# A change to a kernel

A Trainium2 kernel in raw Bass. Each change is traced through the code before it is run; then its result is given, and at the end why.

## The inputs

From the reference program:

~~~python
D_MODEL = 2048
BATCH = 1
SEQ = 256
DEPTH = 1
MIX_WIDTH = D_MODEL
ATTN_WIDTH = MIX_WIDTH // 2
CONV_WIDTH = MIX_WIDTH - ATTN_WIDTH
N_HEADS = 8
HEAD_DIM = ATTN_WIDTH // N_HEADS
QK_DIM = HEAD_DIM // 2
CONV_K = 3
D_FF = ((8 * D_MODEL + 3 * 256 - 1) // (3 * 256)) * 256
N_BUCKETS = 32
MAX_DISTANCE = 128
Q_BLOCK = 128
NORM_EPS = 1e-6
SUBLN_EPS = 1e-5
IN_COLS = 3 * ATTN_WIDTH + 3 * CONV_WIDTH
N_META = 16
HEAD_DIM_2 = 64
RWKV_HEADS = 16
RWKV_WIDTH = RWKV_HEADS * HEAD_DIM_2
FOX_HEADS = 16
FOX_WIDTH = FOX_HEADS * HEAD_DIM_2
DECAY_LORA = 96
AAA_LORA = 96
GATE_LORA = 256
D_FF_2 = -(-8 * D_MODEL // (3 * 256)) * 256
RMS_EPS = 1e-6
GN_EPS = 64e-5
ATTN_SCALE = HEAD_DIM_2 ** -0.5
RWKV_SPLITS = (RWKV_WIDTH, 2 * RWKV_WIDTH, 3 * RWKV_WIDTH,
               3 * RWKV_WIDTH + DECAY_LORA, 3 * RWKV_WIDTH + DECAY_LORA + AAA_LORA)
RWKV_COLS = 3 * RWKV_WIDTH + DECAY_LORA + AAA_LORA + GATE_LORA
FOX_SPLITS = (FOX_WIDTH, 2 * FOX_WIDTH, 3 * FOX_WIDTH)
def setup_inputs(seed=0):
    out = dict(first_inputs(seed))
    for name, value in second_inputs(seed + 1).items():
        if name != "x":
            out[name + "_2"] = value
    return out
def setup_inputs(seed=0):
    import zlib
    import numpy as np
    out = dict(_drawn_inputs(seed))
    spreads = {}
    factors = {'lambda_q1': 3.548,
     'lambda_q2': 56.63,
     'norm1_g_2': 2.999,
     'rwkv_w2_2': 8.0,
     'rwkv_a0_2': 7.363,
     'rwkv_k_k_2': 64.0,
     'rwkv_k_a_2': 5.288,
     'rwkv_gn_w_2': 30.381,
     'rwkv_gn_b_2': 64.0,
     'fox_q_norm_g_2': 8.0,
     'fox_k_norm_g_2': 8.0,
     'norm2_g_2': 8.0}
    for name, (base, spread) in spreads.items():
        noise = np.random.default_rng([zlib.crc32(name.encode()), seed]).standard_normal(out[name].shape)
        drawn = base * np.exp(spread * noise) if base else spread * noise
        out[name] = __import__('jax').numpy.asarray(drawn.astype(out[name].dtype))
    for name, factor in factors.items():
        out[name] = (out[name] * factor).astype(out[name].dtype)
    return out
~~~

## The kernel

This version passes the check below. Parts that the changes do not touch are left out, as marked.

~~~python
import itertools
import math
from contextlib import ExitStack
import numpy as np
import concourse.bass as bass
from concourse import mybir
P = 128
D = 2048
SEQ = 256
META = 16
TOK = META + SEQ
KT = D // P
FF = 5632
FT = FF // P
HEADS = 8
# ... lines 16 to 20 left out
CT = 1024 // P
LANES = 16
# ... lines 23 to 27 left out
GATE0 = RWKV_COLS + 3 * 1024 + LANES
# ... lines 29 to 34 left out
MASKED = -1e30
# ... lines 36 to 41 left out
ALU = mybir.AluOpType
ACT = mybir.ActivationFunctionType
AX = mybir.AxisListType.X
def constants():
# ... lines 46 to 51 stand in the diff
    s, t = p[:, None], p[None, :]
    parts["gram_mask"] = np.concatenate([s < t, s <= t], axis=1)
    i, j = p[:, None] % BLOCK, np.arange(BLOCK)[None, :]
    parts["upper8"] = (i < j) & (i // 8 == j // 8)
# ... lines 56 to 59 left out
    parts["joins"] = np.concatenate(joins, axis=1)
    parts["ident_blocks"] = i == j
    parts["room"] = np.zeros((P, 640))
    parts["chunk_starts"] = np.ones((P, META + 2 * P + 3))
# ... lines 64 to 75 stand in the diff
    n = np.maximum(dist, 0)
    exact = BUCKETS // 2
    nf = np.maximum(n, exact).astype(np.float32)
    large = exact + (np.log(nf / np.float32(exact)) / np.float32(math.log(MAX_DIST / exact))
                     * np.float32(BUCKETS - exact)).astype(np.int32)
    bucket = np.where(n < exact, n, np.minimum(large, BUCKETS - 1))
    hot = np.zeros((P, dist.size))
    hot[bucket, np.arange(dist.size)] = 1
    parts["bucket_hot"] = hot
    parts["line_mask"] = np.tile(np.where(dist >= 0, 0.0, MASKED), (P, 1))
    at, out = {}, []
    n = 0
    for name, a in parts.items():
        at[name] = (n, n + a.shape[1])
        out.append(a.astype(np.float32))
        n += a.shape[1]
    return np.concatenate(out, axis=1), at
class Order:
    def __init__(self, sem, steps):
        self.sem, self.steps, self.next = sem, {s: n + 1 for n, s in enumerate(steps)}, 0
        assert len(self.steps) == len(steps)
    def did(self, step):
        self.next += 1
        assert self.steps[step] == self.next, (step, self.steps[step], self.next)
        return self.sem, 1
    def after(self, step):
        return self.sem, self.steps[step]
# ... lines 103 to 111 left out
def transformer_pair_kernel(nc, a, out, table_at):
    ctx = ExitStack()
    with ctx:
        sb = lambda name, shape, dt=F32: ctx.enter_context(nc.sbuf_tensor(name, shape, dt))
        sem = lambda name: ctx.enter_context(nc.semaphore(name))
# ... lines 117 to 119 left out
        act = sb("act", [P, 2, KT, TOK], F32R)
        act_hi, act_lo = act[:, 0], act[:, 1]
        res = sb("res", [P, KT, TOK])
        n_tab = max(e for n, (b, e) in table_at.items() if n not in ("bucket_hot", "line_mask"))
        tab = sb("tab", [P, n_tab])
        T = {n: tab[:, b:e] for n, (b, e) in table_at.items() if e <= n_tab}
# ... lines 126 to 128 left out
        ones = sb("ones", [P, P])
# ... lines 130 to 141 left out
        psum = ctx.enter_context(nc.psum_tensor("psum", [P, 8, 512], F32))
        def area(at, *shape):
            n = int(np.prod(shape))
            v = arena[:, at:at + n]
            if len(shape) == 2:
                v = v.rearrange("p (a b) -> p a b", b=shape[1])
            elif len(shape) == 3:
                v = v.rearrange("p (a b c) -> p a b c", b=shape[1], c=shape[2])
# ... lines 150 to 155 stand in the diff
                                        ACT.Copy)
        def root_hi(rows, n):
            nc.scalar.activation(root[0:LANES, 0:n], rows, ACT.Sqrt)
            return nc.scalar.activation(rows, rows, ACT.Sqrt)
        def root_lo(rows, n):
            return nc.vector.tensor_tensor(root[32:32 + LANES, 0:n], rows, root[0:LANES, 0:n].bitcast(F32),
# ... lines 162 to 171 left out
        X = slice(META, TOK)
# ... lines 173 to 190 left out
        full = range(0, KT, UNIT_K)
# ... lines 192 to 223 left out
        L["lora"].extra = [cols(w_in2, k, GATE0 - LANES, 0, 64) for k in full]
# ... lines 225 to 262 left out
        def unit_hi(lin, i, s, halves=range(2)):
# ... lines 264 to 269 left out
            for h in halves:
                nc.scalar.activation(w_hi[:, s % 2, 2 * h:2 * h + 2, 0:wd],
                                     w_raw[:, s % RAW, 2 * h:2 * h + 2, 0:wd],
                                     ACT.Copy).then_inc(hi_ready, 1)
# ... lines 274 to 293 left out
        def unit_mm(lin, i, s, tiles, k0, tok, start, stop, first_of_bank=None, back=3, bank_wait={},
# ... lines 295 to 297 left out
            def begin(m, place):
                if start and place is not None and place >= 0:
                    wait(pe, acc_free, lin.t0 + lin.tiles * i + place - back)
                    if m in bank_wait:
                        pe.wait_ge(*bank_wait[m])
# ... lines 303 to 374 left out
        def stream_pe(lin, tok, hooks={}, widths=(P,) * 4, ks=None, made=0, bank_wait={}, by_k=None,
# ... lines 376 to 379 left out
            def body(i):
                tok = R_TOK if r_tiles(lin, i) else all_tok
                ntok = 512 if lin in wide else tok.stop - tok.start
                for s in range(n):
# ... lines 384 to 388 left out
                    bank = first_bank(lin, i, g)
# ... lines 390 to 395 left out
                    unit_mm(lin, i, s, tiles, k0, tok, k == 0, k == size - 1, back=7 if apart else 3,
                            mid=mid.get((i, s) if isinstance(i, int) else None, {}),
                            bank_wait=bank_wait.get((i, s) if isinstance(i, int) else None, {}),
# ... lines 399 to 429 left out
        def side_hi(first, lin, u, n):
# ... lines 431 to 436 left out
            nc.scalar.activation(side_view(w_hi, u % 2, 4 * n, 4), side_view(w_raw, u % RAW, 4 * n, 4),
                                 ACT.Copy).then_inc(hi_ready if n % 2 else side_hi_ready, 1)
# ... lines 439 to 522 left out
        def down_act(lin, act_base):
            def body(i, slot):
# ... lines 525 to 530 left out
                nc.scalar.activation(act_hi[:, 4 * slot:4 * slot + 4, X], hid[:, bass.ds(4 * i, 4), :],
                                     ACT.Copy).then_inc(act_hi_ready, 1)
# ... lines 533 to 553 left out
        def rows_unit(slot, x0, banks, first, last, b_done, mid=None):
            pe = nc.tensor
            for b in range(2):
                half = slice(META + b * P, META + (b + 1) * P)
# ... lines 558 to 594 left out
        def rows_pe(lin, lo_base):
            pe = nc.tensor
            def body(i, slot):
# ... lines 598 to 600 left out
                for s in range(4):
# ... lines 602 to 606 left out
                    for b in range(2):
                        out_rows = psum[:, 2 * s + b, :]
                        half = slice(META + b * P, META + (b + 1) * P)
                        for k in range(UNIT_K):
                            w1, w0 = w_hi[:, s % 2, k], w_lo[:, s % 2, k]
                            x1, x0 = act_hi[:, 4 * slot + k, half], act_lo[:, 4 * slot + k, half]
# ... lines 613 to 657 left out
        SQ = area(14400, KT, TOK)
        sq_done, sums_done, mean_done, var_done, inv_done, rstd_done = (
            sem(n) for n in ("sq_done", "sums_done", "mean_done", "var_done", "inv_done", "rstd_done"))
        NORM = {n: q for q, n in enumerate(("pre", "fpre", "n1", "n2"))}
        sum_sq = sb("sum_sq", [P, TOK])
        def norm_inv(name, tok, bank=4):
            n = tok.stop - tok.start
            def f():
                nc.vector.wait_ge(mean_done, NORM[name] + 1)
                nc.vector.tensor_scalar(inv[:, tok], psum[:, bank, 0:n], 1.0 / D, RMS_EPS,
                                        ALU.mult, ALU.add).then_inc(var_done, 1)
                nc.vector.wait_ge(var_done, NORM[name] + 1)
                nc.vector.reciprocal(inv[:, tok], inv[:, tok]).then_inc(inv_done, 1)
            return f
        def norm_rstd(name, tok):
            def f():
                nc.scalar.wait_ge(inv_done, NORM[name] + 1)
                nc.scalar.activation(rstd[:, tok], inv[:, tok], ACT.Sqrt).then_inc(rstd_done, 1)
            return f
        ACT_BASE, LO_BASE, at, at_lo = {}, {}, 0, 0
        for n in ("w_in", "w_out", "ffn", "down", "rkv", "branch", "w_o", "ffn2", "down2"):
            ACT_BASE[n], LO_BASE[n] = at, at_lo
            at += L[n].iters if n.startswith("down") else KT
            at_lo += L[n].iters if n.startswith("down") else KT
# ... lines 682 to 693 left out
        def part_hi(name, src, k, tok, gain=None):
            if k % 4 == 0:
                parts_free(name, k)
            nc.scalar.activation(act_hi[:, k, tok], src, ACT.Copy,
# ... lines 698 to 720 left out
        n_part = area(3 * KT * SEQ + 3 * SEQ, 4, TOK)
        row_sq, row_sum, row_std = small[:, 24:32], small[:, 60:62], small[:, 62:64]
        NORM_BANK = 3
        (post_rows, post_sq, post_total, post_std, post_rstd, scaled_act, scaled_dve, post_turned,
         post_added, group_sq, group_half, group_sum) = (sem(n) for n in (
             "post_rows", "post_sq", "post_total", "post_std", "post_rstd", "scaled_by_act", "scaled_by_dve",
             "post_turned", "post_added", "group_sq", "group_half", "group_sum"))
        class GroupNorm:
            def __init__(self, nth, tok, squares=None, parts=None, bank=4):
                self.nth, self.tok, self.bank = nth, tok, bank
                self.squares, self.parts = (SQ, n_part) if squares is None else (squares, parts)
            def group_square(self, g):
                nc.scalar.activation(self.squares[:, 4 * g:4 * g + 4, 0:self.tok.stop - self.tok.start],
# ... lines 734 to 751 stand in the diff
                self.q, self.lin, self.gain = q, lin, gain
                self.nxt, self.gain_next, self.tok, self.norm = nxt, gain_next, tok, norm
            def rows(self, g, b):
                return psum[:, post_banks(g)[b], :]
# ... lines 756 to 775 left out
            def scale_act(self, g, b):
                nc.scalar.wait_ge(post_rstd, 2 * self.q + b + 1)
                nc.scalar.activation(f_rows[:, b, UNIT_C * g:UNIT_C * (g + 1)], self.rows(g, b), ACT.Copy,
# ... lines 779 to 784 left out
            def turned(self, k):
                bank = (7, 0, 1, 2, 3, 0, 1, 2)[k // 2] - (k == 1)
                return psum[:, bank, SEQ * (k % 2):SEQ * (k % 2) + SEQ]
            def turn(self, *ks):
                pe, q = nc.tensor, self.q
                for k in ks:
# ... lines 791 to 799 left out
                    for b in range(2):
                        mm = pe.transpose(self.turned(k)[:, b * P:(b + 1) * P],
                                          f_rows[:, b, k * P:(k + 1) * P], ident)
                    mm.then_inc(post_turned, 1)
            def pe_hooks(self):
                return {0: [lambda: self.turn(*range(6))], 1: [lambda: self.turn(*range(6, 12))],
                        2: [lambda: self.turn(*range(12, KT))]}
            def add(self, k):
                nc.vector.wait_ge(post_turned, 16 * self.q + (k + 1 if k < 2 else k // 2 * 2 + 2))
                nc.vector.scalar_tensor_tensor(out=res[:, k, X], in0=self.turned(k), scalar=self.gain(k),
                                               in1=res[:, k, X], op0=ALU.mult, op1=ALU.add) \
                    .then_inc(post_added, 1)
            def hi(self, *ks):
                for k in ks:
                    nc.scalar.wait_ge(post_added, 16 * self.q + k + 1)
                    part_hi(self.nxt, res[:, k, self.tok], k, self.tok, self.gain_next(k))
            def lo(self, k):
                part_lo(self.nxt, res[:, k, self.tok], k, self.tok, self.gain_next(k))
            def act_end(self):
                half = lambda s, h: unit_hi(L[self.nxt], 0, s, [h])
# ... lines 820 to 831 left out
                half(1, 0)
                self.hi(4)
                half(1, 1)
                self.hi(5, 6, 7)
                half(2, 0)
                self.hi(8)
                half(2, 1)
# ... lines 839 to 841 left out
                half(3, 0)
                self.hi(12)
                half(3, 1)
# ... lines 845 to 853 left out
            def dve_end(self):
# ... lines 855 to 863 left out
                for k in range(1, KT):
# ... lines 865 to 872 left out
                self.lo(KT - 1)
            def norm_inv(self):
                norm_inv(self.norm, self.tok, NORM_BANK)()
                nc.vector.wait_ge(rstd_done, NORM[self.norm] + 1)
            def bank_wait(self):
                return {NORM_BANK: (var_done, NORM[self.norm] + 1)}
        x_in = area(0, 2, D)
        meta_in = area(2 * D, D)
        line_tab = area(3 * D, 2, SEQ + P - 1)
        rows_in = area(3 * D + 800, 2, P)
        bias_in = area(3 * D + 800 + 256, HEADS)
        s_x = [sem(f"x_loaded{g}") for g in range(4)]
        s_meta, s_ident, s_tab, s_line, s_lam = (
            sem(n) for n in ("meta_loaded", "ident_loaded", "tables_loaded", "line_tables_loaded",
                             "lambda_loaded"))
        s_rows = [sem("rows_loaded0"), sem("rows_loaded1")]
# ... lines 889 to 900 stand in the diff
        ROWS = ([("norm_mix_pre", 0, G_PRE), ("norm_mix_post", 0, G_POST), ("norm_ffn_pre", 0, G_FPRE),
                 ("norm_ffn_post", 0, G_FPOST), ("conv_norm_gain", 0, G_CONV), ("conv_w", 0, W_CONV),
                 ("subln_gain", 0, G_SUBLN)]
                + [("norm1_g_2", 1, G_N1), ("norm2_g_2", 1, G_N2), ("rwkv_a0_2", 1, V_A0),
                   ("rwkv_k_k_2", 1, V_KK), ("rwkv_k_a_2", 1, V_KA), ("rwkv_r_k_2", 1, V_RK),
# ... lines 906 to 912 stand in the diff
                c = slice(512 * g, 512 * g + 512)
                sp.dma_start(x_in[:, :, c], x[:, :, c]).then_inc(s_x[g], 16)
            lin = L["w_in"]
            quarter(0)
            quarter(1)
            for u in range(4):
                sp.dma_start(w_raw[:, u], lin.units[u](0)).then_inc(raw_ready[u], 16)
# ... lines 920 to 922 left out
        def rows_load(eng, group):
            eng.wait_ge(cleared, 1)
            n = 0
            for name, g, r in ROWS:
# ... lines 927 to 937 left out
                eng.dma_start(rows_in[r:r + v.shape[0], g, 0:v.shape[1]], v).then_inc(s_rows[g], 16)
# ... lines 939 to 942 left out
            for r, c0, rows_n, width in ((MU_RKV, 0, 24, P), (MU_W, 3072, 1, LORA),
                                         (MU_A, 3072 + LORA, 1, LORA), (MU_G, 3072 + 2 * LORA, 2, P)):
                eng.dma_start(rows_in[r:r + rows_n, 1, 0:width],
# ... lines 946 to 948 left out
            for r, name in ((G_FQ, "fox_q_norm_g_2"), (G_FK, "fox_k_norm_g_2")):
                for h in range(2):
                    eng.dma_start(rows_in[r:r + 1, 1, h * RHD:(h + 1) * RHD], a[name]) \
                        .then_inc(s_rows[1], 16)
                    n += 1
            return n
        ROWS0 = sum(g == 0 for name, g, r in ROWS)
# ... lines 956 to 961 stand in the diff
            sp.dma_start(bias_in[0:BUCKETS, :], a["rel_bias"]).then_inc(s_line, 16)
            for n, name in enumerate(("lambda_q1", "lambda_k1", "lambda_q2", "lambda_k2")):
                sp.dma_start(lam_in[:, n, :], a[name].broadcast_to([P, QK])).then_inc(s_lam, 16)
        lines = area(3 * D + 800 + 256 + 8, HEADS, SEQ + P - 1)
        def start_pe_x(g):
# ... lines 967 to 973 stand in the diff
                if g:
# ... lines 975 to 983 stand in the diff
                pe.transpose(psum[:, 0, 0:P], rows_in[:, 0], ident).then_inc(*start_pe.did("vec0"))
        def start_pe_vec1():
            pe = nc.tensor
# ... lines 987 to 993 stand in the diff
                pe.wait_ge(*start_dve.after("bias_parts"))
                pe.wait_ge(acc_free, L["w_in"].t0 + 8)
            for h in (2 * n, 2 * n + 1):
                if h >= 2:
                    pe.wait_ge(*start_dve.after(("line", h - 2)))
                pe.matmul(psum[:, 6 + h % 2, 0:SEQ + P], bias_r[:, h:h + 1].broadcast_to([2 * BUCKETS, P]),
                          hot_r, start=True, stop=True) \
                    .then_inc(*start_pe.did(("line", h)))
        def start_act_x(g):
# ... lines 1003 to 1009 stand in the diff
            for k in range(4 * g, 4 * g + 4):
                if k % 2 == 0:
                    s.wait_ge(*start_dve.after(("x", k)))
                else:
                    s.wait_ge(*start_act.after(("x", k)))
                part_hi("w_in", res[:, k, X], k, X, va(G_PRE + k))
                if k in (0, 3):
                    unit_hi(L["w_in"], 0, 0, [k // 3])
        def start_act_lambda():
            nc.scalar.wait_ge(*start_dve.after("l_sum"))
            nc.scalar.activation(lam[:, 2:4], lam[:, 0:2], ACT.Exp).then_inc(*start_act.did("exp_lambda"))
        def start_dve_clear():
            v = nc.vector
            v.memset(rows_in, 0.0).then_inc(cleared, 1)
            v.memset(ones[:, :], 1.0)
            v.memset(lam[:, 7:8], RMS_EPS)
        def start_dve_x(g):
# ... lines 1027 to 1033 stand in the diff
            for k in range(4 * g, 4 * g + 4):
                part_lo("w_in", res[:, k, X], k, X, va(G_PRE + k))
                if k in (0, 3):
# ... lines 1037 to 1044 stand in the diff
            v.wait_ge(*start_dve.after("l_mul"))
            v.tensor_reduce(lam[:, 0:2], lam_in[:, 0::2], AX, ALU.add) \
                .then_inc(*start_dve.did("l_sum"))
            v.tensor_scalar(lam[:, 5:6], va(G_SUBLN), 1.0 - LAMBDA_INIT, None, ALU.mult) \
                .then_inc(*start_dve.did("subln"))
# ... lines 1050 to 1054 left out
            v.tensor_copy(bias_r[0:BUCKETS, :], bias_in[0:BUCKETS, :]).then_inc(*start_dve.did("bias_hi"))
            v.wait_ge(*start_dve.after("bias_hi"))
            v.tensor_tensor(bias_r[BUCKETS:2 * BUCKETS, :], bias_in[0:BUCKETS, :],
                            bias_r[0:BUCKETS].bitcast(F32), ALU.subtract) \
                .then_inc(*start_dve.did("bias_parts"))
# ... lines 1060 to 1071 left out
        q_t, k_t, v_t, gb_t, gc_t, hc_t = (proj[:, CT * n:CT * (n + 1)] for n in range(6))
# ... lines 1073 to 1077 left out
        H = HEADS
# ... lines 1079 to 1081 left out
        for i in range(H + 2):
            at_pe_steps += [("scores", i)] * (i < H) + [("o", i - 2)] * (i >= 2) + [("wt", i - 1)] * (1 <= i <= H)
            at_act_steps += [("o", i - 2), ("osq", i - 2)] * (i >= 2) + [("wt", i - 1)] * (1 <= i <= H)
            at_act_steps += [("exp", i)] * (i < H)
            if i < H:
# ... lines 1087 to 1089 left out
        at_pe_steps += ["osum"] + [("spread", h) for h in range(H)] + ["csum"]
# ... lines 1091 to 1096 left out
        at_pe = Order(sem("attn_pe"), at_pe_steps)
        at_act = Order(sem("attn_act"), at_act_steps)
        at_dve = Order(sem("attn_dve"), at_dve_steps)
        conv_z = sem("conv_z")
        mx, sums, rs = small[:, 0:8], small[:, 8:16], small[:, 16:24]
        rows_sm = small2[0:H, 0:SEQ]
        CONV_DST = [gc_t, hc_t, gb_t]
        n_side_conv = L["conv"].iters
        def mixer_pe(side):
            pe = nc.tensor
            pe.wait_ge(*start_dve.after(("line", H - 1)))
            side(4)
            pe.wait_ge(proj_done, L["w_in"].iters)
            for n in range(4):
                for j in range(4):
                    b, h = divmod(4 * n + j, H)
                    mm = pe.transpose(psum[:, n, j * P:(j + 1) * P], v_t[:, h, b * P:(b + 1) * P], ident)
                mm.then_inc(*at_pe.did(("v", n)))
            side(2)
            for i in range(H + 2):
                if i < H:
# ... lines 1118 to 1121 left out
                    for b in range(2):
                        for c in range(2):
                            r = slice(c * QK, (c + 1) * QK)
                            n = P * (b + 1)
                            mm = pe.matmul(psum[:, 2 * (i % 2) + c, P * b:P * b + n],
                                           q_t[r, i, b * P:(b + 1) * P], k_t[r, i, 0:n],
# ... lines 1128 to 1140 left out
                if 1 <= i <= H:
# ... lines 1142 to 1145 left out
                    pe.transpose(wt[:, 0:P], w[:, 0:P], ident)
                    pe.transpose(wt[:, P:2 * P], w[:, P:2 * P], ident)
                    pe.transpose(wt[:, 2 * P:3 * P], w[:, 2 * P:3 * P], ident) \
                        .then_inc(*at_pe.did(("wt", h)))
# ... lines 1150 to 1156 stand in the diff
            pe.wait_ge(*at_act.after("orstd"))
            for h in range(H):
                if h >= 4:
                    pe.wait_ge(*at_dve.after(("a", h - 4)))
                pe.matmul(psum[:, 2 + h % 4, 0:SEQ], ident[0:H, h:h + 1].broadcast_to([H, P]),
# ... lines 1162 to 1165 left out
        def mixer_conv_sum():
            pe = nc.tensor
            for j in (0, 2, 4, 6, 7):
# ... lines 1169 to 1172 left out
                mm = pe.matmul(psum[:, 5, 0:SEQ], ones[:, :], gc_t[:, j], start=j == 0, stop=j == CT - 1)
            mm.then_inc(*at_pe.did("csum"))
        def mixer_act(side):
            s = nc.scalar
            side(4)
            for n in range(4):
                s.wait_ge(*at_pe.after(("v", n)))
                s.activation(v_tok[:, n // 2, (n % 2) * 512:(n % 2 + 1) * 512], psum[:, n, :],
                             ACT.Copy).then_inc(*at_act.did(("v", n)))
            side(2)
            for i in range(H + 2):
                if i >= 2:
                    h = i - 2
                    s.wait_ge(*at_pe.after(("o", h)))
                    s.activation(q_t[:, h], psum[:, 5, 0:SEQ], ACT.Copy) \
                        .then_inc(*at_act.did(("o", h)))
                    s.activation(k_t[:, h], psum[:, 5, 0:SEQ], ACT.Square) \
                        .then_inc(*at_act.did(("osq", h)))
                if 1 <= i <= H:
                    h = i - 1
                    s.wait_ge(*at_pe.after(("wt", h)))
                    s.activation(wt_buf[:, h % 2], psum[:, 4, 0:384], ACT.Copy) \
                        .then_inc(*at_act.did(("wt", h)))
                if i < H:
# ... lines 1197 to 1208 left out
                side({0: 7, H - 1: 9, H: 6, H + 1: 4}.get(i, 13))
            table(ACT.Sqrt)
            for j in range(CT):
                s.wait_ge(conv_z, j + 1)
                s.activation(gc_t[:, j], hc_t[:, j], ACT.Copy, scale=va(W_CONV + 2 * CT + j)) \
# ... lines 1214 to 1222 left out
            def c_hi(j):
                s.wait_ge(*at_dve.after(("c", j)))
                s.activation(act_hi[:, CT + j, X], hc_t[:, j], ACT.Copy).then_inc(act_hi_ready, 1)
# ... lines 1226 to 1228 left out
            for j in range(CT):
# ... lines 1230 to 1232 left out
                s.activation(act_hi[:, j, X], v_t[:, j], ACT.Copy).then_inc(act_hi_ready, 1)
# ... lines 1234 to 1242 left out
        def mixer_dve(side):
            v = nc.vector
            side(6)
            for i in range(H + 1):
                if i < H:
# ... lines 1248 to 1293 left out
                    side({0: 6, H - 1: 8}.get(i, 12))
# ... lines 1295 to 1374 left out
        def part_lo_n(name, src, k, nth):
            nc.vector.wait_ge(act_hi_ready, ACT_BASE[name] + nth + 1)
# ... lines 1377 to 1418 left out
        def place(*shape):
            nonlocal at0
            v = area(at0, *shape)
            at0 += int(np.prod(shape))
# ... lines 1423 to 1452 left out
        rows_kk = small2[0:LANES]
# ... lines 1454 to 1489 left out
        rd, ra, rp = (Order(sem(n), s) for n, s in (("rwkv_dve", rw_dve_steps), ("rwkv_act", rw_act_steps),
# ... lines 1491 to 1506 left out
        def rwkv_pool():
# ... lines 1508 to 1524 left out
            g.dma_start(f_bias[32:32 + LANES, :], a["fox_f_bias_2"].rearrange("a h -> h a")) \
                .then_inc(fox_bias_loaded, 16)
            g.wait_ge(post_added, 2 * KT)
# ... lines 1528 to 1549 left out
        def blocks_of(bank, nq):
            return psum[:, bank, 0:BLOCK * nq].rearrange("p (q t) -> p q t", q=nq)
        PRO_SLOTS, STEP_SLOTS = 20, 31
        def rwkv_pe(side):
            pe = nc.tensor
# ... lines 1555 to 1561 stand in the diff
                else:
                    mm.then_inc(kk_used, 1)
            def front(j):
                b = j % 2
# ... lines 1566 to 1579 left out
            for j in range(8):
                side(4)
                pe.wait_ge(*rd.after(("rk", j)))
                pe.matmul(psum[:, 0, 0:TOK], T["head_sum"], diff[:, 0], start=True, stop=True) \
# ... lines 1584 to 1587 left out
                for n, src in enumerate((bh[:, c1], kh[:, c1], zt(16 + j)[:, c1], zt(16 + j)[:, PIECES[2]])):
                    pe.transpose(psum[:, 1, n * P:(n + 1) * P], src, ident)
                hs = [slice(h * RHD, (h + 1) * RHD) for h in range(2)]
                for n, src in enumerate((bh[:, 0:META], kh[:, 0:META], zt(16 + j)[:, 0:META])):
                    for h in range(2):
                        mm = pe.matmul(psum[mh[h], 2, n * RHD:(n + 1) * RHD], src[hs[h]],
                                       ident[hs[h], hs[h]], start=True, stop=True)
# ... lines 1595 to 1623 left out
                def product(bank, l, r_, step, nq=5):
                    for q in range(nq):
                        for b in range(4 if q < 4 else 2):
                            mm = pe.matmul(psum[rows32(b), bank, cols32(q)], l[rows32(b), q], r_[rows32(b), q],
# ... lines 1628 to 1748 left out
                side(2 if j < 7 else 1)
                pe.wait_ge(*rd.after(("ys", j)))
                pe.matmul(psum[:, 3, 0:SEQ], T["head_center"], ys, start=True, stop=True) \
                    .then_inc(*rp.did(("yc", j)))
# ... lines 1753 to 1759 stand in the diff
            pe.wait_ge(*rd.after("ylo"))
            for j in range(8):
                b, g2 = j % 2, gate_w[j % 4]
                pe.wait_ge(loaded_g2[j % 4], 16 * (j // 4 + 1))
# ... lines 1764 to 1776 left out
        def shifted(n):
# ... lines 1778 to 1783 left out
            nc.scalar.activation(shifts[n % 3][0:rows], z[0:rows, n, 0:TOK], ACT.Copy,
# ... lines 1785 to 1799 left out
        def lerps(f, i, s):
            some = lambda ns: [lambda n=n: f(n) for n in ns]
            t = 4 * (i - 1)
            at = lambda s: s if i == 6 else (i, s)
            return {at(s): some(range(t, t + 3)), at(4): some([t + 3])}
# ... lines 1805 to 1809 left out
        def rwkv_act(side):
# ... lines 1811 to 1835 left out
            for j in range(8):
# ... lines 1837 to 1845 left out
                def decay(dst, at, sign):
                    scale = sign * DECAY_SCALE
                    s.activation(dst[:, 0:META], ld_meta[:, at:at + META], ACT.Exp, scale=scale)
                    s.activation(dst[:, META:TOK].rearrange("p (c t) -> p c t", c=2),
                                 ld_chunks[:, :, at:at + P], ACT.Exp, scale=scale)
# ... lines 1851 to 1861 left out
                s.activation(toks.rearrange("p a b -> p (a b)"), psum[:, 1, :], ACT.Copy)
                for h in range(2):
                    ins = s.activation(tokm[mh[h]].rearrange("p a b -> p (a b)"),
                                       psum[mh[h], 2, 0:3 * RHD], ACT.Copy)
                ins.then_inc(*ra.did(("toks", j)))
                side(6)
                def copy(dst, src):
                    return s.activation(dst, src, ACT.Copy)
                def evac(step, of, dst, bank, nq=5):
                    s.wait_ge(*of)
                    copy(dst, blocks_of(bank, nq)).then_inc(*ra.did((step, j)))
# ... lines 1873 to 2168 left out
        fd, fa, fp = (Order(sem(n), s) for n, s in (("fox_dve", fd_steps), ("fox_act", fa_steps),
# ... lines 2170 to 2190 left out
        def fox_dve(side):
# ... lines 2192 to 2211 left out
            ins.then_inc(*fd.did("zeros"))
            v.wait_ge(*fd.after("zeros"))
            v.memset(qn[0][C_ROW[0]:C_ROW[0] + 1], 1.0)
            v.memset(qn[1][C_ROW[1]:C_ROW[1] + 1], 1.0).then_inc(*fd.did("ones"))
# ... lines 2216 to 2272 left out
        def fox_pool():
            g = nc.gpsimd
            g.wait_ge(*fd.after("ones"))
# ... lines 2276 to 2287 left out
        def fox_act(side):
# ... lines 2289 to 2311 left out
            def weights(j):
                s.wait_ge(*fp.after(("wt", j)))
                s.activation(fwt, psum[:, 0:2, 0:384], ACT.Copy)
                s.activation(fwm[0:META], psum[0:META, 3, :].rearrange("p (h t) -> p h t", h=2),
                             ACT.Copy).then_inc(*fa.did(("wt", j)))
            def outs(j):
                s.wait_ge(*fp.after(("o", j)))
                s.activation(fq[:, j, X], psum[:, 2, 0:SEQ], ACT.Copy).then_inc(*fa.did(("o", j)))
# ... lines 2320 to 2351 left out
        def fox_pe(side):
# ... lines 2353 to 2373 left out
            for j in range(8):
                for n, rows in enumerate((slice(0, 32), qk_rows[1])):
                    at = 14 - 2 * j
# ... lines 2377 to 2460 left out
        merged = area(FOX_AT + 8 * TOK, KT, SEQ)
# ... lines 2462 to 2482 left out
        def branch_evac(i, g):
# ... lines 2484 to 2486 left out
            for m in range(4):
# ... lines 2488 to 2491 left out
                v.tensor_tensor(dst, psum[:, b:b + 1, 0:SEQ], gate_tiles[KT * g + 4 * i + m], ALU.mult) \
# ... lines 2493 to 2497 left out
        def add_evac(i, g):
            lin, v = L["w_o"], nc.vector
            for m in range(4):
                wait_tile(lin, i, g, m)
                t, b = res[:, bass.ds(4 * i + m, 1), X], first_bank(lin, i, g) + m
                v.tensor_tensor(t, psum[:, b:b + 1, 0:SEQ], t, ALU.add).then_inc(acc_free, 1)
        y_out = area(14400, 2, D)
        res_blocks = area(14400, KT, SEQ)
# ... lines 2506 to 2508 left out
        def block_turn(g):
            c = slice(4 * g, 4 * g + 4)
            for k in range(4 * g, 4 * g + 4):
                ins = nc.vector.transpose(res_blocks[:, k], res[:, k, X])
            ins.then_inc(blocks_done, 1)
        def blocks_store():
            nc.gpsimd.wait_ge(blocks_done, 4)
            rows_at = res_dram.rearrange("(c i) (k a j) -> a i k c j", i=BLOCK, k=KT, j=BLOCK)
            for q in range(4):
                part = res_blocks[BLOCK * q:BLOCK * (q + 1)].rearrange("p k (c j) -> p k c j", j=BLOCK)
                for k in range(KT):
                    nc.gpsimd.dma_start(rows_at[q][:, k], part[:, k]).then_inc(blocks_out, 16)
        def rows_load_back():
            nc.gpsimd.wait_ge(blocks_out, 16 * 4 * KT)
# ... lines 2523 to 2537 left out
        PRE_BANK = 7
        pre = GroupNorm(0, X, bank=PRE_BANK)
        LAST_MEAN = 3
        last_norm = GroupNorm(3, X, area(6144, KT, SEQ), area(6144 + KT * SEQ, 4, SEQ), LAST_MEAN)
# ... lines 2542 to 2548 left out
        def _(sp):
# ... lines 2550 to 2565 left out
        def _(pe):
            start_pe_x(0)
            start_pe_x(1)
            stream_pe(L["w_in"], X, both(
# ... lines 2570 to 2576 stand in the diff
            rows_out_pe(L["w_out"], parts_wait("w_out"), mixer_conv_sum)
            stream_pe(L["ffn"], X, p.pe_hooks(), by_k=LO_BASE["ffn"], mid={(0, 4): {2: p.group_mean}},
                      bank_wait={(0, 4): p.bank_wait()})
            p = posts[1]
            down_pe(L["down"], LO_BASE["down"])
            stream_pe(L["rkv"], ALL, p.pe_hooks(), by_k=LO_BASE["rkv"], mid={(1, 0): {2: p.group_mean}},
                      bank_wait={(1, 0): p.bank_wait()})
# ... lines 2584 to 2590 left out
            stream_pe(L["ffn2"], X, both(parts_wait("ffn2"), {4: [last_norm.group_mean]}),
                      bank_wait={(0, 4): {LAST_MEAN: (var_done, NORM["n2"] + 1)}})
            rows_pe(L["down2"], LO_BASE["down2"])
        @block.scalar
        def _(act):
            rows_load(act, 0)
            start_act_x(0)
            stream_act(L["w_in"], {1: [lambda: start_act_x(1)],
                                   2: [lambda: pre.group_square(0), lambda: pre.group_square(1),
                                       lambda: start_act_x(2)],
                                   3: [lambda: start_act_x(3)],
                                   4: [lambda: pre.group_square(2), lambda: pre.group_square(3)],
                                   (1, 2): [norm_rstd("pre", X), start_act_lambda]}, made=1)
# ... lines 2604 to 2629 left out
            for k in range(KT):
# ... lines 2631 to 2636 left out
            for k in range(KT):
# ... lines 2638 to 2641 left out
                part_hi("ffn2", res[:, k, X], k, X, vb(G_N2 + k))
# ... lines 2643 to 2647 left out
        def _(v):
# ... lines 2649 to 2651 left out
            def to_proj(i, g):
                if isinstance(i, int) and i == 0:
                    unit_lo(lin, 1, 1)
                    start_dve_vec1()
                    norm_inv("pre", X, PRE_BANK)()
                    v.wait_ge(rstd_done, NORM["pre"] + 1)
# ... lines 2658 to 2662 left out
            stream_dve(lin, to_proj, both(
                {1: [lambda: start_dve_x(1)],
                 2: [lambda: pre.group_part(0), lambda: start_dve_x(2), lambda: pre.group_part(1)],
                 3: [lambda: start_dve_x(3)],
                 4: [lambda: pre.group_part(2), lambda: pre.group_part(3)]},
                {at: [lambda n=n: start_dve_lines(n)] for n, at in enumerate(((2, 2), (2, 3), (2, 4), (3, 1)))}),
# ... lines 2669 to 2706 left out
            for k in range(8, KT):
# ... lines 2708 to 2714 left out
            for k in range(8, KT):
# ... lines 2716 to 2726 left out
            def ffn2_take(i, g):
                if isinstance(i, int) and i == 0 and g == 0:
                    unit_lo(L["ffn2"], 0, 5)
                    norm_inv("n2", X, LAST_MEAN)()
                    v.wait_ge(rstd_done, NORM["n2"] + 1)
# ... lines 2732 to 2777 left out
~~~

## The check

Each version is built for the chip and then run in the instruction-level simulator with its race detector on. The run must end, and the outputs must be finite and agree with the reference within bounds. A version can fail by a data race, a semaphore race, a deadlock, NaN or inf, wrong values, a read of memory that it has not written, or a refusal by the build. The simulator fills memory that was never written with NaN and refuses most reads of bytes that still belong to an earlier tile.

## Change 1, to the kernel above

~~~diff
--- before.py
+++ after.py
@@ -46,6 +46,12 @@
     p = np.arange(P)
     parts = {}
     parts["ident"] = np.eye(P)
+    sel = np.zeros((P, 46))
+    sel[:64, 14], sel[64:, 15] = 1, 1
+    parts["half_to_row"] = sel
+    sel = np.zeros((P, 15))
+    sel[:, 7] = 1
+    parts["tile_to_row"] = sel
     half = (p[:, None] // RHD) == (p[None, :] // RHD)
     parts["head_sum"] = half.astype(float)
     parts["head_center"] = np.eye(P) - half / RHD
@@ -64,12 +70,6 @@
     parts["chunk_starts"][:, [0, META + 1, META + P + 2]] = 0
     k = np.arange(TOK)[None, :]
     parts["fox_mask"] = np.where(k <= P + META + p[:, None], 0.0, MASKED)
-    sel = np.zeros((P, 46))
-    sel[:64, 14], sel[64:, 15] = 1, 1
-    parts["half_to_row"] = sel
-    sel = np.zeros((P, 15))
-    sel[:, 7] = 1
-    parts["tile_to_row"] = sel
     c = np.arange(LANES)[None, :]
     parts["lanes"] = (p[:, None] == c) | (p[:, None] == 32 + c)
     dist = 255 - np.arange(SEQ + P - 1)
@@ -150,6 +150,9 @@
             return v
         line_dram = nc.dram_tensor("bias_lines", [HEADS, P, SEQ + P], F32, kind="Internal").ap()
         ident = T["ident"]
+        def sum_into(name, row):
+            at = table_at[name][0] + row
+            return tab[:, at:at + P]
         def pick_lanes(j):
             return nc.scalar.activation(pick[:, :].rearrange("p (h n) -> p h n", h=2),
                                         T["lanes"][0:48, 2 * j:2 * j + 2].unsqueeze(2).broadcast_to([48, 2, RHD]),
@@ -734,18 +737,24 @@
                                      res[:, 4 * g:4 * g + 4, self.tok], ACT.Square).then_inc(group_sq, 1)
             def group_part(self, g):
                 n, v = self.tok.stop - self.tok.start, nc.vector
+                half = lambda q: self.squares[:, 4 * q:4 * q + 2, 0:n]
                 v.wait_ge(group_sq, 4 * self.nth + g + 1)
-                one, two = self.squares[:, 4 * g:4 * g + 2, 0:n], self.squares[:, 4 * g + 2:4 * g + 4, 0:n]
-                v.tensor_tensor(one, one, two, ALU.add).then_inc(group_half, 1)
+                v.tensor_tensor(half(g), half(g), self.squares[:, 4 * g + 2:4 * g + 4, 0:n], ALU.add) \
+                    .then_inc(group_half, 1)
                 v.wait_ge(group_half, 4 * self.nth + g + 1)
-                v.tensor_tensor(self.parts[:, g, 0:n], one[:, 0], one[:, 1], ALU.add).then_inc(group_sum, 1)
+                if g > 0:
+                    if g > 1:
+                        v.wait_ge(group_sum, 4 * self.nth + g - 1)
+                    v.tensor_tensor(half(0), half(0), half(g), ALU.add).then_inc(group_sum, 1)
+                if g == 3:
+                    v.wait_ge(group_sum, 4 * self.nth + 3)
+                    v.tensor_tensor(self.parts[:, 0, 0:n], half(0)[:, 0], half(0)[:, 1], ALU.add) \
+                        .then_inc(group_sum, 1)
             def group_mean(self):
                 n = self.tok.stop - self.tok.start
-                for g in range(4):
-                    nc.tensor.wait_ge(group_sum, 4 * self.nth + g + 1)
-                    mm = nc.tensor.matmul(psum[:, self.bank, 0:n], ones[:, :], self.parts[:, g, 0:n],
-                                          start=g == 0, stop=g == 3)
-                mm.then_inc(mean_done, 1)
+                nc.tensor.wait_ge(group_sum, 4 * self.nth + 4)
+                nc.tensor.matmul(psum[:, self.bank, 0:n], ones[:, :], self.parts[:, 0, 0:n],
+                                 start=True, stop=True).then_inc(mean_done, 1)
         class Post(GroupNorm):
             def __init__(self, q, lin, gain, nxt, gain_next, tok, norm):
                 GroupNorm.__init__(self, q + 1, tok, bank=NORM_BANK)
@@ -889,12 +898,12 @@
         cleared = sem("cleared")
         x_of = lambda g: [("x", k) for k in range(4 * g, 4 * g + 4)]
         line_of = lambda n: [("line", 2 * n), ("line", 2 * n + 1)]
-        start_pe = Order(sem("start_pe"), x_of(0) + ["vec0"] + x_of(1) + x_of(2) + x_of(3) + ["vec1"]
+        start_pe = Order(sem("start_pe"), x_of(0) + ["vec0"] + x_of(1) + x_of(2) + x_of(3) + ["meta"]
                          + [("line", h) for h in range(HEADS)])
         start_act = Order(sem("start_act"), [("x", k) for k in range(1, KT, 2)]
                           + ["exp_lambda"])
         start_dve = Order(sem("start_dve"), x_of(0)[::2] + ["vec"] + x_of(1)[::2] + x_of(2)[::2]
-                          + x_of(3)[::2] + ["vec1", "l_mul", "l_sum", "subln", "bias_hi", "bias_parts"]
+                          + x_of(3)[::2] + ["vec1", "meta", "l_mul", "l_sum", "subln", "bias_hi", "bias_parts"]
                           + line_of(0) + line_of(1) + ["lambda"] + line_of(2) + line_of(3))
         proj_done = sem("proj_done")
         lines_out, bias_loaded = sem("lines_out"), [sem("bias_loaded0"), sem("bias_loaded1")]
@@ -906,7 +915,6 @@
                    ("rwkv_gn_w_2", 1, V_GNW), ("rwkv_gn_b_2", 1, V_GNB)])
         def start_sp():
             sp = nc.sync
-            sp.dma_start(meta_in[0:META], a["meta_tokens_2"]).then_inc(s_meta, 16)
             sp.dma_start(tab[:, 0:P], a["tables"][:, 0:P]).then_inc(s_ident, 16)
             x = a["x"][0].rearrange("(t p) d -> p t d", p=P)
             def quarter(g):
@@ -956,6 +964,7 @@
         ROWS1 = len(ROWS) - ROWS0 + 8
         def start_sp_late():
             sp = nc.sync
+            sp.dma_start(meta_in[0:META], a["meta_tokens_2"]).then_inc(s_meta, 16)
             sp.dma_start(tab[:, P:], a["tables"][:, P:n_tab]).then_inc(s_tab, 16)
             sp.dma_start(line_tab, a["line_tables"].rearrange("p (a n) -> p a n", a=2)) \
                 .then_inc(s_line, 16)
@@ -967,7 +976,6 @@
             pe = nc.tensor
             if g == 0:
                 pe.wait_ge(s_ident, 16)
-                pe.wait_ge(s_meta, 16)
             pe.wait_ge(s_x[g], 16)
             for m in range(4):
                 k = 4 * g + m
@@ -975,9 +983,8 @@
                     o = start_act if m % 2 else start_dve
                     pe.wait_ge(*o.after(("x", k - 4)))
                 c = slice(k * P, (k + 1) * P)
-                pe.transpose(psum[:, 4 + m, 0:META], meta_in[0:META, c], ident[0:META, 0:META])
-                pe.transpose(psum[:, 4 + m, META:META + P], x_in[:, 0, c], ident)
-                pe.transpose(psum[:, 4 + m, META + P:TOK], x_in[:, 1, c], ident) \
+                pe.transpose(psum[:, 4 + m, 0:P], x_in[:, 0, c], ident)
+                pe.transpose(psum[:, 4 + m, P:SEQ], x_in[:, 1, c], ident) \
                     .then_inc(*start_pe.did(("x", k)))
             if g == 0:
                 pe.wait_ge(s_rows[0], 16 * ROWS0)
@@ -987,7 +994,12 @@
             pe.wait_ge(s_tab, 16)
             pe.wait_ge(s_rows[1], 16 * ROWS1)
             pe.wait_ge(*start_dve.after(("x", 14)))
-            pe.transpose(psum[:, 6, 0:P], rows_in[:, 1], ident).then_inc(*start_pe.did("vec1"))
+            pe.transpose(psum[:, 6, 0:P], rows_in[:, 1], ident)
+            pe.wait_ge(s_meta, 16)
+            for k in range(KT):
+                mm = pe.transpose(psum[:, 6, P + META * k:P + META * (k + 1)], meta_in[0:META, k * P:(k + 1) * P],
+                                  ident[0:META, 0:META])
+            mm.then_inc(*start_pe.did("meta"))
         def start_pe_lines(n):
             pe = nc.tensor
             if n == 0:
@@ -1003,7 +1015,7 @@
             s = nc.scalar
             for k in (4 * g + 1, 4 * g + 3):
                 s.wait_ge(*start_pe.after(("x", k)))
-                s.activation(res[:, k], psum[:, 4 + k % 4, 0:TOK], ACT.Copy) \
+                s.activation(res[:, k, X], psum[:, 4 + k % 4, 0:SEQ], ACT.Copy) \
                     .then_inc(*start_act.did(("x", k)))
             if g == 0:
                 s.wait_ge(*start_dve.after("vec"))
@@ -1027,7 +1039,7 @@
             v = nc.vector
             for k in (4 * g, 4 * g + 2):
                 v.wait_ge(*start_pe.after(("x", k)))
-                v.tensor_copy(res[:, k], psum[:, 4 + k % 4, 0:TOK]).then_inc(*start_dve.did(("x", k)))
+                v.tensor_copy(res[:, k, X], psum[:, 4 + k % 4, 0:SEQ]).then_inc(*start_dve.did(("x", k)))
             if g == 0:
                 v.wait_ge(*start_pe.after("vec0"))
                 v.tensor_copy(vec[:, 0], psum[:, 0, 0:P]).then_inc(*start_dve.did("vec"))
@@ -1037,8 +1049,10 @@
                     unit_lo(L["w_in"], 0, 0, [k // 3])
         def start_dve_vec1():
             v = nc.vector
-            v.wait_ge(*start_pe.after("vec1"))
+            v.wait_ge(*start_pe.after("meta"))
             v.tensor_copy(vec[:, 1], psum[:, 6, 0:P]).then_inc(*start_dve.did("vec1"))
+            v.tensor_copy(res[:, :, 0:META], psum[:, 6, P:P + KT * META].rearrange("p (k t) -> p k t", t=META)) \
+                .then_inc(*start_dve.did("meta"))
             v.wait_ge(s_lam, 64)
             v.tensor_tensor(lam_in[:, 0::2], lam_in[:, 0::2], lam_in[:, 1::2], ALU.mult) \
                 .then_inc(*start_dve.did("l_mul"))
@@ -1150,7 +1164,7 @@
                 side({0: 12, H - 1: 14, H: 6, H + 1: 4}.get(i, 18))
             pe.wait_ge(*at_act.after(("osq", H - 1)))
             for h in range(H):
-                mm = pe.matmul(psum[0:H, 1, 0:SEQ], T["tile_to_row"][:, 7 - h:15 - h], k_t[:, h],
+                mm = pe.matmul(psum[:, 1, 0:SEQ], sum_into("tile_to_row", 7 - h), k_t[:, h],
                                start=h == 0, stop=h == H - 1)
             mm.then_inc(*at_pe.did("osum"))
             side(8)
@@ -1555,7 +1569,7 @@
             for j in range(8):
                 side(2)
                 pe.wait_ge(*ra.after(("kksq", j)))
-                mm = pe.matmul(psum[0:LANES, 0, 0:TOK], T["half_to_row"][:, 14 - 2 * j:30 - 2 * j],
+                mm = pe.matmul(psum[:, 0, 0:TOK], sum_into("half_to_row", 14 - 2 * j),
                                diff[:, j % 2], start=j == 0, stop=j == 7)
                 if j == 7:
                     mm.then_inc(*rp.did("kksum"))
@@ -1753,7 +1767,7 @@
             side(8)
             pe.wait_ge(*ra.after("ysq"))
             for j in range(8):
-                mm = pe.matmul(psum[0:LANES, 0, 0:SEQ], T["half_to_row"][:, 14 - 2 * j:30 - 2 * j],
+                mm = pe.matmul(psum[:, 0, 0:SEQ], sum_into("half_to_row", 14 - 2 * j),
                                y_sq[:, j], start=j == 0, stop=j == 7)
             mm.then_inc(*rp.did("ysum"))
             side(8)
@@ -2570,7 +2584,7 @@
                 {1: [lambda: start_pe_x(2)], 2: [lambda: start_pe_x(3)]},
                 {4: [pre.group_mean, start_pe_vec1]},
                 {(2, n + 1): [lambda n=n: start_pe_lines(n)] for n in range(4)}),
-                bank_wait={(1, 0): {2: start_dve.after("vec1"), 3: (var_done, NORM["pre"] + 1)}},
+                bank_wait={(1, 0): {2: start_dve.after("meta"), 3: (var_done, NORM["pre"] + 1)}},
                 by_k=LO_BASE["w_in"])
             mixer_pe(beside(side_pe((L["conv"], lambda t: X))))
             p = posts[0]
~~~

### Trace

1. Hunks in the diff's order.
 - `constants`: `half_to_row` (46 columns) and `tile_to_row` (15) move to directly after `ident`.
 - `sum_into(name, row)`: a 128-column window of `tab`.
 - `group_part`/`group_mean`: squares fold in place in `half(0)`; one matmul from `parts[:, 0]`; semaphores `group_half`, `group_sum`.
 - `start_pe`: step `vec1` becomes `meta`. `start_dve`: gains `meta`.
 - The `meta_in` load moves from `start_sp` to `start_sp_late`.
 - `start_pe_x`: drops the `s_meta` wait and the META transposes; x lands at columns 0:256 of banks 4..7.
 - `start_pe_vec1`: adds 16 META transposes into bank 6.
 - ACT and DVE evacuations write `res[:, k, X]`; DVE adds the `res[:, :, 0:META]` copy.
 - `osum` (bank 1), `kksum` and `ysum` (bank 0) write 128 partitions.
 - `bank_wait` for m=2 waits on `meta`.

2. Table layout. `ident` is 0:128, `half_to_row` 128:174, `tile_to_row` 174:189, then `head_sum` 189:317. Is the host array still matched to its map? `at[name]` is built in the same loop as the concatenation, so both move together. The total is unchanged, so `n_tab` is too. The split load `tab[:, 0:P]` still carries exactly `ident`. Other uses through `T[...]` follow the map.

3. Windows. `sum_into("half_to_row", 14 - 2 * j)`: j=0 gives 142:270, where window columns 0 and 1 are the two half selectors; j=3 starts at 136, selectors at 6 and 7; j=7 starts at 128, selectors at 14 and 15. Rows 0..15 otherwise see zeros: the 46-wide piece reaches window column 31 at j=0, beyond 15. `tile_to_row` with `7 - h`: h=0 gives 181:309, selector at column 0; h=3 gives 178, selector at 3; h=7 gives 174, selector at 7. For rows 0..7 the last needed column is 181+7=188, still inside 174:189. Rows 32 (or 8) upward receive sums from neighbouring tables; these are finite since `tab` is loaded under `s_tab`, which PE waited for in `start_pe_vec1`. The output has 128 partitions and 256 or 272 fp32 columns, inside one 2 KiB bank. The operands keep their dtype.

4. Do the wider outputs hit another live user? For `osum`, bank 1 last held scores of an even head, 6; PE waits `at_act.after(("osq", H - 1))`, behind the head-7 output, after the weights of head 6 were consumed. The later spreads use banks 2..5. For `kksum` and `ysum`, bank 0 in quadrant 0 was already taken over the same span, for `kksum` with `side` calls between accumulation steps. Only a tenant confined to quadrants 1..3 would be new. The printed bank 0 tenants (`front`'s `head_sum` matmul, `psum[:, 0, 0:TOK]`) cover all partitions. Some readers of bank 0 are in omitted lines, so that part remains a small doubt. The PSUM page of the Trainium skill counts collisions by bank and 32-partition quadrant, which makes this the correct test.

5. `group_part` counts, nth=0. g=0: `group_half` 1, no `group_sum`. g=1: waits `group_half` 2, adds `half(1)` into `half(0)`, `group_sum` 1. g=2: waits half 3 and sum `0+2-1`=1, then sum 2. g=3: waits half 4 and sum 2, then sum 3; waits 3, writes `parts[:, 0]`, sum 4. Is each in-place read of `half(0)` ordered? The g=1 add needs g=0's half, covered by `group_half` 2 since increments 1 and 2 are all that precede. The later ones have the explicit sum waits. Four increments per norm keep `4 * self.nth` right: for nth=3, the base is 12 and the final wait is 16. The Vector page of the Trainium skill says the per-op DRAIN does not make a same-engine read-after-write safe; each such pair here has a semaphore wait.

6. Does ACT overwrite `half(0)` while it is still being folded? `group_square(g)` writes 4g..4g+3 only, so g=1..3 never touch tiles 0 and 1. The next norm's square comes after the residual adds that depend on this norm's result. `n_part` is 13056:14144, below SQ at 14400, and the last norm's parts start at 10240, exactly after its squares 6144:10240. Four groups of 4 tiles become 2, then 1 tile; the all-ones matmul gives the full sum, so the `1.0 / D` scale remains right.

7. META data. DMA into arena 4096:6144, signalled on `s_meta`; PE waits `s_meta, 16` before transposing it. Can the projection output overwrite it first? `to_proj` at i=0 calls `start_dve_vec1`, which waits for PE `meta`, before the projection evacuation. `line_tab` begins at 6144 and `rows_in` at 6944, so they are disjoint.

8. Bank 6 at `start_pe_vec1`. PE waits DVE `("x", 14)`, the last reader, 4+14%4=6. `vec1` uses 0:128; META tiles use 128+16k: k=0 128:144, k=8 256:272, k=15 368:384, under 512. The transposes are single complete writes, so the clearing of written-bits harms no sum in this bank. One increment on the last matmul covers the first transpose: the tensor page of the Trainium skill says matmuls complete in program order. DVE waits `meta`, copies both parts, and the new `bank_wait` holds the next tenant until the second copy ends.

9. Step numbering. PE: x12..15, `meta`, lines. DVE: x's, `vec1`, `meta`, `l_mul`; the function issues them in that order, so the asserts hold. Deadlock? PE `meta` needs only `s_tab`, rows, DVE x14 and `s_meta`; the meta DMA is issued just before the tab DMA already needed there. DVE reaches `start_dve_vec1` after the norm parts that PE's `group_mean` needs. No cycle in printed lines.

10. `res` coverage. X is 16:272; each k gets 256 columns from 0:SEQ, and META columns come from `psum[:, 6, P:P + KT * META]` with k outer and t inner, matching the transposes. `pre` and `part_hi("w_in")` use X only. The first full-token reader belongs to the rkv norm; DVE's wait for `l_mul` on `start_dve` covers completion of `meta`, well before its residual increments reach ACT.

11. Weighing. No certain fault was found. The riskiest access is the widened bank 0 write of `kksum`/`ysum`; its printed gates are `ra.after(("kksq", j))` and `ra.after("ysq")`, with quadrant 0 already exclusively held. The in-place fold is closed by `v.wait_ge(group_sum, 4 * self.nth + g - 1)`. The forecast is that the version passes, with the omitted bank 0 readers as the remaining doubt.

Verdict before the run: it passes the check (chance of passing: 85 in 100).

### Result

The version passed the check. It also gave the right result on a Trainium2 chip.

## Why change 1 passed

A near version failed with a data race:

~~~text
PsumBankConflict: PSUM bank conflict (core 0): DVE READ(psum) and the earlier PE WRITE(psum) both use PSUM bank 6, partitions 0-31, and nothing orders them: the earlier instruction is PE instruction #179 and engine DVE is only synchronized with PE instructions through #163.
Prior Instruction I-977 :  PE Matmult out=[dt.float32@psum_set+3440:[[4096, 128], [1, 16]]] in=[dt.float32@tab_set:[[2032, 16], [1, 16]], dt.float32@arena_set+6016:[[19500, 16], [1, 128]]] start_tensor_calc=True stop_tensor_calc=True is_transpose=True tile_size=(32, 128) tile_position=(0, 0)  update:S[start_pe]++1
[cut]
~~~

From that version to this one:

~~~diff
--- before.py
+++ after.py
@@ -899,5 +899,5 @@
         x_of = lambda g: [("x", k) for k in range(4 * g, 4 * g + 4)]
         line_of = lambda n: [("line", 2 * n), ("line", 2 * n + 1)]
-        start_pe = Order(sem("start_pe"), x_of(0) + ["vec0"] + x_of(1) + x_of(2) + x_of(3) + ["vec1", "meta"]
+        start_pe = Order(sem("start_pe"), x_of(0) + ["vec0"] + x_of(1) + x_of(2) + x_of(3) + ["meta"]
                          + [("line", h) for h in range(HEADS)])
         start_act = Order(sem("start_act"), [("x", k) for k in range(1, KT, 2)]
@@ -995,5 +995,5 @@
             pe.wait_ge(s_rows[1], 16 * ROWS1)
             pe.wait_ge(*start_dve.after(("x", 14)))
-            pe.transpose(psum[:, 6, 0:P], rows_in[:, 1], ident).then_inc(*start_pe.did("vec1"))
+            pe.transpose(psum[:, 6, 0:P], rows_in[:, 1], ident)
             pe.wait_ge(s_meta, 16)
             for k in range(KT):
@@ -1050,7 +1050,6 @@
         def start_dve_vec1():
             v = nc.vector
-            v.wait_ge(*start_pe.after("vec1"))
+            v.wait_ge(*start_pe.after("meta"))
             v.tensor_copy(vec[:, 1], psum[:, 6, 0:P]).then_inc(*start_dve.did("vec1"))
-            v.wait_ge(*start_pe.after("meta"))
             v.tensor_copy(res[:, :, 0:META], psum[:, 6, P:P + KT * META].rearrange("p (k t) -> p k t", t=META)) \
                 .then_inc(*start_dve.did("meta"))
~~~

The place most easily broken is PSUM bank 6, which now holds two products for DVE: `rows_in[:, 1]` turned into 0:128, and sixteen META tiles in 128:384. Disjoint columns do not help. The Trainium skill's page on PSUM counts a conflict by bank and 32-partition quadrant, and the message reports one in bank 6, partitions 0-31.

In the near version the first transpose incremented `("vec1")`, and DVE copied `psum[:, 6, 0:P]` after `start_pe.after("vec1")`, while PE could still be writing META tiles. The message's PE #179 writes psum+3440, which is 6*512+368, the k=15 tile, and carries the `start_pe` increment. DVE was synchronized only through #163, sixteen instructions earlier: the `vec1` transpose.

Here `v.wait_ge(*start_pe.after("meta"))` stands before both copies, and the only increment is on the last of the sixteen. The skill's TensorE page has matmuls complete in program order, so it covers all seventeen writes. The next tenant waits on `start_dve.after("meta")`, and the earlier reader is closed by `start_dve.after(("x", 14))`.

The other risk, the in-place fold of the squares, is closed by the `group_half` and `group_sum` waits. The widened sums add only finite table columns in rows from 8 or 16 up; the needed rows still meet selectors or zeros. The chip also gave the right result.

The trace in hindsight. The forecast was right. Step 8 decided it: bank 6, columns 128:144 to 368:384, one increment on the last transpose, and the DVE wait before both copies. The near version's failure confirms that this wait matters. Step 4 has a false attribution: "`front`'s `head_sum` matmul" is issued in the later `for j in range(8)` loop, outside `def front(j)`; its footprint, `psum[:, 0, 0:TOK]`, was stated correctly. The remaining numbers recount. Step 4 left open the unseen readers of bank 0, and step 7 rested on left-out projection evacuation lines. The check and the chip run found no fault from either; the left-out lines themselves stay unseen.

To carry over. When several transposes share one PSUM bank and another engine reads part of it, check that its wait covers the last write to the bank in that quadrant that does not itself wait for the read, not only the write of the columns it reads. Check too that the bank's next tenant waits for the last read.
